# A change to a kernel

A Trainium2 kernel in raw Bass. Each change is traced through the code before it is run; then its result is given, and at the end why.

## The inputs

From the reference program:

~~~python
D_MODEL = 1024
BATCH = 1
SEQ = 128
DEPTH = 4
DEC_BATCH = 1
DEC_SEQ = 128
PAST_LEN = 128
GRID_W = 64
N_MIXERS = 4
N_HYENA = (DEPTH + 3) // 4
N_GLA = (DEPTH + 2) // 4
N_FNET = (DEPTH + 1) // 4
N_POOL = DEPTH // 4
HY_ORDER = 2
HY_BANDS = 8
HY_EMB = 1 + 2 * HY_BANDS
HY_FILTER_HIDDEN = 64
HY_FAST_DECAY = 0.3
HY_SLOW_DECAY = 1.5
HY_DECAY_TARGET = 1e-2
GLA_HEADS = 4
GLA_DK = D_MODEL // 2 // GLA_HEADS
GLA_DV = D_MODEL // GLA_HEADS
GLA_GATE_RANK = 16
GLA_GATE_NORMALIZER = 16.0
GLA_CHUNK = 64
FNET_GROUPS = 4
POOL_WINDOWS = (2, 4, 8, 16)
POOL_GROUP = D_MODEL // len(POOL_WINDOWS)
MOE_GROUPS = 4
MOE_PER_GROUP = 4
MOE_EXPERTS = MOE_GROUPS * MOE_PER_GROUP
MOE_HIDDEN = D_MODEL // 2
NORM_EPS = 1e-6
kernel_name = 'hybrid_diffusion_trunk_step'
~~~

The reference program's inputs, by name, type and shape:

~~~text
x_prompt: float32 [1, 128, 1024]
x_sample: float32 [1, 128, 1024]
state_gla: float32 [1, 1, 2, 4, 128, 256]
c: float32 [1, 1024]
c_ctx: float32 [1024]
w_ada: float32 [4, 1024, 6144]
b_ada: float32 [4, 6144]
norm_g: float32 [4, 2, 1024]
hy_w_in: float32 [1, 1024, 3072]
hy_b_in: float32 [1, 3072]
hy_conv_w: float32 [1, 3, 3072]
hy_conv_b: float32 [1, 3072]
hy_f_w1: float32 [1, 17, 64]
hy_f_b1: float32 [1, 64]
hy_f_freq: float32 [1, 64]
hy_f_w2: float32 [1, 64, 64]
hy_f_b2: float32 [1, 64]
hy_f_w3: float32 [1, 64, 4096]
hy_skip: float32 [1, 2, 1024]
hy_w_out: float32 [1, 1024, 1024]
hy_b_out: float32 [1, 1024]
gla_w_q: float32 [1, 1024, 512]
gla_w_k: float32 [1, 1024, 512]
gla_w_v: float32 [1, 1024, 1024]
gla_w_g: float32 [1, 1024, 1024]
gla_w_gk1: float32 [1, 2, 1024, 16]
gla_w_gk2: float32 [1, 2, 16, 512]
gla_b_gk: float32 [1, 2, 512]
gla_norm_g: float32 [1, 256]
gla_w_o: float32 [1, 1024, 1024]
fn_w_out: float32 [1, 1024, 1024]
fn_b_out: float32 [1, 1024]
pool_w: float32 [1, 4, 256, 256]
pool_b: float32 [1, 1024]
pool_scale: float32 [1, 1024]
moe_w_rg: float32 [4, 1024, 4]
moe_w_re: float32 [4, 1024, 16]
moe_w1: float32 [4, 16, 1024, 512]
moe_w3: float32 [4, 16, 1024, 512]
moe_w2: float32 [4, 16, 512, 1024]
final_g: float32 [1024]
~~~

## The kernel

This version passes the check below. Parts that the changes do not touch are left out, as marked.

~~~python
import math
from contextlib import ExitStack
import numpy as np
import concourse.bass as bass
from concourse import mybir
F32 = mybir.dt.float32
BF16 = mybir.dt.bfloat16
I32 = mybir.dt.int32
U8 = mybir.dt.uint8
ALU = mybir.AluOpType
ACT = mybir.ActivationFunctionType
AX = mybir.AxisListType
D = 1024
L = 128
G = 2
NT = G * L
P = 128
KD = D // P
LAYERS = 4
GRID_W = 64
EPS = 1e-6
HY_BANDS, HY_HID, HY_ORDER = 8, 64, 2
# ... lines 23 to 25 left out
EXPERTS, EGROUPS, FF = 16, 4, 512
SLOTS = 64
PAIRS = EXPERTS // 2
RING = 6
# ... lines 30 to 41 left out
def constants():
# ... lines 43 to 62 left out
    dft = np.concatenate([fwd_re, fwd_im, kf_im, kb_re, kb_im, kf_d, kb_d, inv_re, inv_im], axis=1)
    bands = np.linspace(1e-4, HY_BANDS - 1, HY_BANDS)
    a = (2 * np.pi * n / L)[:, None] * bands[None]
    pos = np.concatenate([(n / L)[:, None], np.cos(a), -np.sin(a)], axis=-1).T
    deltas = np.linspace(math.log(1e-2) / 1.5, math.log(1e-2) / 0.3, D)
    window = np.exp(-np.linspace(0, 1, L)[:, None] * np.abs(deltas)[None])
# ... lines 69 to 72 left out
    fnet = np.concatenate([cs, np.cos(tok) / math.sqrt(L * c), -np.sin(tok) / math.sqrt(L * c)], axis=1)
    def mean(length, k):
        m = np.zeros((length, length))
# ... lines 76 to 79 left out
    pool = []
    for g in range(G):
        for k in WINDOWS:
# ... lines 83 to 94 stand in the diff
def piece_stream(layers):
    ada = lambda at: [("ada", n // 3, n % 3, j) for n in ADA_AT[at] if n < 3 * layers for j in range(4)]
    halves = lambda name: [(name, 0), (name, 1)]
    lay = [ada("start") + sum([[("w_in", c), ("w_in", c + 1)] + ada(f"w_in{c + 1}") for c in (0, 2, 4)], [])
# ... lines 99 to 101 left out
           ada("fnet") + halves("fn"),
           [("pool", 0)]]
    used, out, at = [0] * RING, [], 0
    for i in range(layers):
        for what in lay[i]:
            slot = at % RING
# ... lines 108 to 114 left out
def build(nc, a, layers=LAYERS):
# ... lines 116 to 121 left out
    def s(name):
        if name not in sems:
            sems[name] = ctx.enter_context(nc.semaphore(name))
        return sems[name]
    def sb(name, shape, dt=F32):
        return ctx.enter_context(nc.sbuf_tensor(name, shape, dt))
    with ctx:
        ring = [sb(f"ring{i}", [P, PIECE]) for i in range(RING)]
        xT = sb("xT", [P, KD, G, L])
# ... lines 131 to 139 stand in the diff
        scale = sb("scale", [P, LAYERS, 2, KD, G])
        condT = sb("condT", [P, KD, 32])
        rstd = sb("rstd", [P, G, L])
        rows = sb("rows", [P, 512])
        small = sb("small", [P, 4])
        eps, one = small[:, 0:1], small[:, 1:2]
        rw = sb("rw", [P, KD, 20])
        mask = sb("mask", [P, 2, P], U8)
        over = sb("over", [1, 2], I32)
        bank = [ctx.enter_context(nc.psum_tensor(f"bank{i}", [P, 512], F32)) for i in range(8)]
        def ar(lo, *dims):
            n = int(np.prod(dims))
            v = arena[:, lo:lo + n]
            if len(dims) == 1:
                return v
            names = "abcd"[:len(dims)]
            return v.rearrange(f"p ({' '.join(names)}) -> p {' '.join(names)}",
                               **dict(zip(names, dims)))
        def vcol(name, lo, n=1):
            return vec[:, VEC[name] + lo:VEC[name] + lo + n]
# ... lines 160 to 167 left out
        xin = ar(15360, G, D)
        vrows = ar(17408, 4, P)
        w3f = ar(6144, 4096)
        kfb = ar(10240, 2, HY_ORDER, D)
        win = ar(14336, D)
        spec = ar(0, 3, HY_ORDER, D)
        uT = ar(6144, 24, G, L)
        zt = ar(12288, G, D)
        prod = ar(14336, D)
        ysp = ar(15360, 2, D)
# ... lines 178 to 183 stand in the diff
        sil = ar(3072, FF)
        hid = ar(3584, FF)
        hidT = ar(4096, 4, P)
        yv = ar(4608, D)
        sel = ar(5632, G, 2, SLOTS)
# ... lines 189 to 195 stand in the diff
        rt = ar(6800, 1024)
        yb = ar(14336, 4, NT)
        fnp = ar(8192, G, 4, 512)
        fnm = ar(12288, KD, G, L)
        plr = ar(8192, G, 4, 256)
        qT, kT = ar(0, HEADS, G, L), ar(1024, HEADS, G, L)
        vrow = ar(2048, G, D)
        gT = ar(4096, KD, NT)
# ... lines 204 to 231 left out
        r_mx, r_rd = rtv(176, 1), rtv(177, 4)
# ... lines 233 to 263 left out
        def expert_load(sp, kind, e, i, first_expert, full):
            slot = moe_slots[i][2 * kind + e]
            dst = piece(slot, KD, FF) if kind < 2 else piece(slot, 4, D)
            src = expert_dram[kind][bass.ds(first_expert + e, 1)].rearrange("o p k n -> p (o k) n")
            sp.dma_start(dst, src).then_inc(s(f"{full}{slot if full == 'full' else 2 * kind + e}"), 16)
        def needed_rounds(eng, i):
            eng.wait_ge(s("rounds_known"), i + 1)
            return eng.value_load(over[0:1, 0:1], min_val=1, max_val=NT // SLOTS)
# ... lines 272 to 281 left out
        def vector_loads(eng, part):
            for name, t, r, n in vec_layout()[part::2]:
                dst = vrows[r:r + n, t, :]
# ... lines 285 to 287 left out
                elif name in ("hy_f_b1", "hy_f_freq", "hy_f_b2"):
                    src, dst = a[name], vrows[r:r + 1, t, 0:HY_HID]
# ... lines 290 to 297 left out
                eng.dma_start(dst, src).then_inc(s("vrows_loaded"), 16)
        @block.sync
        def _(sp):
# ... lines 301 to 318 left out
            for what, slot, nth in stream:
                if what[0] != "moe":
                    slot_free(slot)
                    src, n = source(what)
                    sp.dma_start(piece(slot, n, 512) if what[0] != "pool" else piece(slot, n, 256), src) \
                        .then_inc(s(f"full{slot}"), 16)
# ... lines 325 to 331 left out
                with sp.Fori(1, PAIRS) as p:
                    for kind in range(3):
                        sem, v = used_up("", kind, 1)
                        sp.wait_ge(sem, (PAIRS * i + p) * v)
                        for e in range(2):
                            expert_load(sp, kind, e, i, EXPERTS * i + p * 2, "full")
                rounds = needed_rounds(sp, i)
                def one_round(b):
                    for kind in range(3):
                        sem, v = used_up("", kind, 1)
                        sp.wait_ge(sem, PAIRS * (i + 1) * v)
# ... lines 343 to 349 left out
                for kind in range(3):
                    for e in range(2):
                        last[moe_slots[i][2 * kind + e]] = (USED[kind], PAIRS * (i + 1) * (2 if kind == 2 else 1))
# ... lines 353 to 356 left out
            if layers > 1:
                sp.wait_ge(s("state_stored"), 32)
# ... lines 359 to 370 stand in the diff
            for w, name in enumerate(("wq", "wk")):
                slot = arrived((name, 0))
                for h in range(HEADS):
                    w8 = piece(slot, KD, 512)
                    for k in range(KD):
                        last = mm(half(4 * w + h), w8[:, k, h * P:h * P + P], hT[:, k].rearrange("p g t -> p (g t)"),
# ... lines 377 to 382 left out
            for h in range(2):
                slot = arrived(("wv", h))
# ... lines 385 to 391 left out
            for m in range(KD):
                if m % 4 == 0:
                    slot = arrived(("wg", m // 4))
# ... lines 395 to 449 left out
            for h in range(HEADS):
                dst = bank[4 + h // 2][:, (h % 2) * NT:(h % 2) * NT + NT]
# ... lines 452 to 466 left out
        def _(pe):
            reg = fb_count(pe, "pe_extra_pairs")
            def arrived(what):
                slot, nth = where[what]
                pe.wait_ge(s(f"full{slot}"), 16 * (nth + 1))
                return slot
            def ada(i, q):
# ... lines 474 to 477 left out
                for k in range(KD):
                    for j in range(4):
                        last = mm(bank[7][32 * j:32 * j + 32, :], condT[:, k, :], piece(slots[j], KD, 512)[:, k, :],
# ... lines 481 to 483 left out
                for t in range(4):
                    last = tr(bank[7][:, t * P:t * P + P], rows[:, t * P:t * P + P], ident)
                last.then_inc(s("ada_tr"), 1)
            def ada_at(point):
# ... lines 488 to 502 stand in the diff
                last.then_inc(s(done), 1)
            def residual(i, name, rhs=None):
                for m in range(KD):
                    if m % 4 == 0:
                        slot = arrived((name, m // 4))
# ... lines 508 to 513 stand in the diff
                    slot = moe_slots[i][n]
                    if pre == "":
                        pe.wait_ge(s(f"full{slot}"), (p + (nbase[n] + 1)) * 16)
# ... lines 517 to 524 left out
                def pair(p, more):
# ... lines 526 to 528 left out
                    for kind, done in ((0, "h1_mm"), (1, "h3_mm")):
# ... lines 530 to 538 left out
                        last.then_inc(s(pre + done), 1)
# ... lines 540 to 573 left out
                for m in range(4):
                    mm(bank[m][:], zeros[:], zeros[:, 0:1].broadcast_to([P, 512]), start=True, stop=False, skip_group_check=True)
                pe.wait_ge(s(pre + "sel_ready"), b + 1)
                gather(None)
                with pe.Fori(0, PAIRS - 1) as p:
# ... lines 579 to 589 stand in the diff
                for g in range(G):
                    for k in range(KD):
                        last = tr(bank[2 * g + k // 4][:, (k % 4) * P:(k % 4) * P + P], hT[:, k, g], ident)
                    if g == 0:
                        last.then_inc(s("htok_tr"), 1)
                        pe.wait_ge(s("logits"), i + 1)
                        for gg in range(G):
                            lt = tr(bank[5][:, gg * 32:gg * 32 + 20], lraw[0:20, gg * P:gg * P + P], ident[0:20, 0:20])
                        lt.then_inc(s("logits_tr"), 1)
# ... lines 599 to 612 stand in the diff
                    moe_round("fb_", b, i)
                further_rounds(pe, i, rounds, reg, one_round)
            pe.wait_ge(s("base_loaded"), 16)
            pe.wait_ge(s("vrows_loaded"), 16 * len(vec_layout()))
            for t in range(4):
                last = tr(bank[4][:, t * P:t * P + P], vrows[:, t, :], ident)
# ... lines 619 to 625 left out
            dft = [cm[:, n * P:n * P + P] for n in range(9)]
            FRE, FIM, KFI, KBR, KBI, KFD, KBD, IRE, IIM = dft
            pe.wait_ge(s("filter_loaded"), 16 * 3)
            mm(bank[5][0:HY_HID, 0:L], fsmall[0:HY_EMB, 1, 0:HY_HID], fsmall[0:HY_EMB, 0, :]).then_inc(s("f_mm"), 1)
            pe.wait_ge(s("f_sin"), 1)
            mm(bank[5][0:HY_HID, 0:L], fsmall[0:HY_HID, 2, 0:HY_HID], fsmall[0:HY_HID, 4, :]).then_inc(s("f_mm"), 1)
# ... lines 632 to 640 left out
            pe.wait_ge(s("x_copied"), 4)
            norm(0)
            def spectra(w):
                mf, mb_ = ((FRE, KBR), (KFI, KBI), (KFD, KBD))[w]
                for o in range(HY_ORDER):
                    for h in range(2):
# ... lines 647 to 649 left out
                        mm(bank[c % 4][:], mf, kfb[:, 0, o, h * 512:h * 512 + 512], start=True, stop=False)
                        mm(bank[c % 4][:], mb_, kfb[:, 1, o, h * 512:h * 512 + 512], start=False, stop=True) \
                            .then_inc(s("spec_mm"), 1)
            for w in range(3):
# ... lines 654 to 668 stand in the diff
            def to_rows(n):
                if n < 2:
                    pe.wait_ge(s("conv_ready"), 8)
                if n:
                    pe.wait_ge(s("zt_ready"), 2 * n)
                if n > 1:
                    pe.wait_ge(s("z_ready"), n - 1)
# ... lines 676 to 678 left out
            def forward(n):
                pe.wait_ge(s("zt_ready"), 2 * n + 2)
                if n:
                    pe.wait_ge(s("prods"), 4 * n)
# ... lines 683 to 686 left out
            def inverse(n):
                pe.wait_ge(s("yspec"), 2 * n + 2)
                pe.wait_ge(s("zt_ready"), min(2 * n + 4, 8))
                if n:
                    pe.wait_ge(s("z_ready"), n)
                for k in range(KD):
                    dst = bank[4 + k // 4][:, (k % 4) * P:(k % 4) * P + P]
# ... lines 694 to 707 left out
            ada_at("conv1")
            forward(3)
            inverse(2)
            ada_at("conv2")
            inverse(3)
            pe.wait_ge(s("z_ready"), 4)
# ... lines 714 to 725 stand in the diff
                    for r in range(4):
                        n = 4 * g + r
# ... lines 728 to 733 stand in the diff
                pe.wait_ge(s("fn_rows"), 8)
                for m in range(KD):
                    for g in range(G):
                        dst = half(m)[:, g * L:g * L + L]
                        rws = fnp[:, g, m // 2]
                        mm(dst, rws[:, (m % 2) * P:(m % 2) * P + P], cl, start=True, stop=False)
                        last = mm(dst, rws[:, 256 + (m % 2) * P:256 + (m % 2) * P + P], sl, start=False, stop=True)
# ... lines 741 to 743 left out
                residual(2, "fn", rhs=fnm)
                moe(2)
# ... lines 746 to 753 stand in the diff
                    for r in range(4):
# ... lines 755 to 760 stand in the diff
                pe.wait_ge(s("pool_rows"), 4)
                for m in range(KD):
                    for g in range(G):
# ... lines 764 to 769 stand in the diff
                pe.wait_ge(s("final_ready"), g + 1)
                for k in range(KD):
                    last = tr(bank[2 * g + k // 4][:, (k % 4) * P:(k % 4) * P + P], hT[:, k, g], ident)
                last.then_inc(s("out_tr"), 1)
        @block.scalar
        def _(act):
            reg = fb_count(act, "act_extra_pairs")
            act_fn = nc.scalar.activation
            chained = [0]
            def chain(ins):
                chained[0] += 1
                ins.then_inc(s("act_chain"), 1)
                act.wait_ge(s("act_chain"), chained[0])
# ... lines 783 to 798 stand in the diff
                    act.wait_ge(s("normed"), KD * n + k + 1)
                    act_fn(hT[:, k, 0], hT[:, k, 0], ACT.Identity, bias=mod[:, i, 24 * w + k, 0:1],
                           scale=scale[:, i, w, k, 0:1]).then_inc(s("h0_ready"), 1)
            def residual(i, bias, src):
                for m in range(KD):
                    act.wait_ge(s("res_mm"), KD * i + m + 1 if i < 3 else KD * i + (m | 1) + 1)
                    if m >= 4:
# ... lines 806 to 811 stand in the diff
                for h in range(2):
                    act_fn(xg[:, 4 * h:4 * h + 4], psum_tok(6 + h, 4), ACT.Copy).then_inc(s(pre + "xg_ready"), 1)
            def moe_round(pre, b):
                def pair(p, more):
                    n = b + p
                    act.wait_ge(s(pre + "h1_mm"), n + 1)
                    act.wait_ge(s(pre + "hid_ready"), n)
                    act_fn(sil[:], bank[4][:], ACT.Silu).then_inc(s(pre + "sil_ready"), 1)
                    if more:
                        evac(pre, n + 1)
                    act.wait_ge(s(pre + "selT_mm"), n + 1)
                    act.wait_ge(s(pre + "scattered"), n)
                    act_fn(selT[:], bank[5][:, 0:NT], ACT.Copy).then_inc(s(pre + "selT_ready"), 1)
                    act.wait_ge(s(pre + "y_mm"), n * 2 + 1)
                    act_fn(yv[:, 0:512], bank[6][:], ACT.Copy).then_inc(s(pre + "yv_lo"), 1)
                evac(pre, b)
                with act.Fori(0, PAIRS - 1) as p:
# ... lines 829 to 835 stand in the diff
                for g in range(G):
                    act.wait_ge(s("htok_tr"), 2 * i + g + 1)
                    for h in range(2):
                        last = act_fn(htok[:, g, h * 512:h * 512 + 512], bank[2 * g + h][:], ACT.Copy)
# ... lines 840 to 847 stand in the diff
                    moe_round("fb_", b)
                    act.wait_ge(s("fb_rounds_added"), b // PAIRS + 1)
                further_rounds(act, i, rounds, reg, one_round)
            act.wait_ge(s("vec_ready"), 1)
            act.wait_ge(s("cond_ready"), 1)
            for g, name in enumerate(("c_ctx", "c")):
                act_fn(condT[:, :, g], vcol(name, 0, KD), ACT.Silu).then_inc(s("cond_ready"), 1)
            for n in range(2):
                act.wait_ge(s("f_arg"), n + 1)
                act_fn(fsmall[0:HY_HID, 4 + n, :], fsmall[0:HY_HID, 3, :], ACT.Sin).then_inc(s("f_sin"), 1)
# ... lines 858 to 866 left out
            for m in range(24):
                act.wait_ge(s("win_mm"), m + 1)
                if m >= 4:
                    act.wait_ge(s("conv_ready"), m - 3)
                act_fn(up[:, m % 4, :, 1:L + 1], bank[m % 4][:, 0:NT].rearrange("p (g t) -> p g t", g=G), ACT.Identity,
                       bias=vcol("hy_b_in", m)).then_inc(s("up_ready"), 1)
            for n in range(4):
                act.wait_ge(s("zt_tr"), n + 1)
                for h in range(2):
                    act_fn(zt[:, n % 2, h * 512:h * 512 + 512], bank[4 + h][:], ACT.Copy).then_inc(s("zt_ready"), 1)
            residual(0, "hy_b_out", quarter)
            moe(0)
            if layers > 1:
                norm(2)
                shift(2)
                for b in range(2):
                    act.wait_ge(s("gla_proj"), b + 1)
                    act_fn(qT[:, 2 * b:2 * b + 2], bank[b][:].rearrange("p (h g t) -> p h g t", h=2, g=G),
                           ACT.Copy, scale=DK ** -0.5).then_inc(s("qk_ready"), 1)
                def gate_logs(d):
# ... lines 887 to 896 left out
                    act_fn(gt[:], gt[:], ACT.Ln, bias=one).then_inc(s("gate_ln"), 1)
                def gate_k(d):
                    act.wait_ge(s("gate_cum"), 2 * d + 1)
                    act_fn(e2[:], gt[:], ACT.Exp, scale=-1.0 / 16).then_inc(s("k_exp"), 1)
                    act.wait_ge(s("gate_cum"), 2 * d + 2)
                    act_fn(gx[:], gx[:], ACT.Exp, scale=1.0 / 16).then_inc(s("k_exp"), 1)
                def gate_q(d):
                    if d:
                        act.wait_ge(s("upd_read"), 3)
                    act_fn(e1[:], gt[:], ACT.Exp, scale=1.0 / 16).then_inc(s("q_exp"), 1)
# ... lines 907 to 917 left out
                for m in range(KD):
                    act.wait_ge(s("gla_proj"), 9 + m)
                    act_fn(gT[:, m], bank[m % 4][:, 0:NT], ACT.Silu).then_inc(s("g_ready"), 1)
                gate_logs(1)
                def k_rows(d):
                    for g in range(G):
                        act.wait_ge(s("kd_tr"), 2 * d + g + 1)
                        act_fn(kdr[:, g], psum_tok(6, 4), ACT.Copy).then_inc(s("kdr_ready"), 1)
# ... lines 926 to 935 left out
                for b in range(2):
                    v = ors[:, 2 * b:2 * b + 2].rearrange("p h t -> p (h t)")
                    chain(act_fn(v, bank[4 + b][:], ACT.Ln, bias=eps, scale=1.0 / DV))
                    act_fn(v, v, ACT.Exp, scale=-0.5).then_inc(s("ors_ready"), 1)
                residual(1, None, quarter)
                moe(1)
            if layers > 2:
                norm(4)
                shift(4)
                for n in range(8):
                    act.wait_ge(s("fn_ch_mm"), n + 1)
                    act_fn(fnp[:, n // 4, n % 4], bank[n % 4][:], ACT.Copy).then_inc(s("fn_rows"), 1)
# ... lines 948 to 964 left out
        def _(dve):
# ... lines 966 to 969 left out
            def chain(ins):
                chained[0] += 1
                ins.then_inc(s("dve_chain"), 1)
                dve.wait_ge(s("dve_chain"), chained[0])
            def ada(i, q):
# ... lines 975 to 979 left out
                dst = mod[:, i, 16 * q:16 * q + 16].rearrange("p (j t) g -> p j t g", j=4)
                bia = b_ada(i, 16 * q, 16).rearrange("p (j t) -> p j t", j=4).unsqueeze(3).broadcast_to([P, 4, 4, G])
                tt(dst, src, bia, ALU.add).then_inc(s("mod_ready"), 1)
                dve.wait_ge(s("mod_ready"), n + 1)
                if q != 1:
                    w = q // 2
                    ng = vcol("norm_g", 16 * i + 8 * w, KD).unsqueeze(2).broadcast_to([P, KD, G])
                    chain(stt(scale[:, i, w], mod[:, i, 24 * w + 8:24 * w + 16], 1.0, ng, ALU.add, ALU.mult))
            def ada_at(point):
# ... lines 989 to 997 stand in the diff
                    if k:
                        dve.wait_ge(s("normed"), KD * n + k)
                        ts(hT[:, k - 1, 1], hT[:, k - 1, 1], scale[:, i, w, k - 1, 1:2],
                           mod[:, i, 24 * w + k - 1, 1:2], ALU.mult, ALU.add).then_inc(s("h1_ready"), 1)
            def residual(i, gate):
                for m in range(KD):
# ... lines 1004 to 1007 left out
                    last.then_inc(s("x_added"), 1)
            g1 = lambda i: lambda m, g: mod[:, i, 16 + m, g:g + 1]
            def build_sel(pre, n, p):
                r = rank[:, :, bass.ds(p * 2, 2)].unsqueeze(3).broadcast_to([P, G, 2, SLOTS])
                io = iota.unsqueeze(1).unsqueeze(1).broadcast_to([P, G, 2, SLOTS])
                tt(sel[:], io, r, ALU.is_equal).then_inc(s(pre + "sel_ready"), 1)
            def moe_round(pre, b, i):
                def pair(p, more):
                    n = b + p
                    dve.wait_ge(s(pre + "sel_ready"), n + 1)
                    dve.wait_ge(s(pre + "selT_mm"), n)
                    c = comb[:, :, bass.ds(p * 2, 2)].unsqueeze(3).broadcast_to([P, G, 2, SLOTS])
                    tt(selw[:], sel[:], c, ALU.mult).then_inc(s(pre + "selw_ready"), 1)
                    if more:
                        dve.wait_ge(s(pre + "gathered"), n + 1)
                        dve.wait_ge(s(pre + "selw_ready"), n + 1)
                        build_sel(pre, n + 1, p + 1)
                    dve.wait_ge(s(pre + "sil_ready"), n + 1)
                    dve.wait_ge(s(pre + "h3_mm"), n + 1)
                    dve.wait_ge(s(pre + "hidT_mm"), n)
                    tt(hid[:], sil[:], bank[5][:], ALU.mult).then_inc(s(pre + "hid_ready"), 1)
                    dve.wait_ge(s(pre + "hidT_mm"), n + 1)
                    dve.wait_ge(s(pre + "y_mm"), n * 2)
                    v.tensor_copy(hidT[:], psum_tok(4, 4)).then_inc(s(pre + "hidT_ready"), 1)
# ... lines 1032 to 1038 stand in the diff
                for m in range(KD):
                    if m in (0, 2, 4):
                        dve.wait_ge(s(pre + "summed"), b // PAIRS * 3 + m // 2 + 1)
                    elif m == 6:
                        dve.wait_ge(s(pre + "scattered"), b + PAIRS)
                    for g in range(G):
                        last = stt(xT[:, m, g], half(m)[:, g * L:g * L + L], mod[:, i, 40 + m, g:g + 1],
                                   xT[:, m, g], ALU.mult, ALU.add)
                    if pre == "":
                        last.then_inc(s("x_added"), 1)
                if pre:
                    last.then_inc(s("fb_rounds_added"), 1)
# ... lines 1051 to 1055 left out
            def moe(i):
# ... lines 1057 to 1073 left out
                tt(memb.rearrange("p g (q e) -> p g q e", q=4), r_og.unsqueeze(3).broadcast_to([P, G, 4, 4]),
                   r_mt.unsqueeze(2).broadcast_to([P, G, 4, 4]), ALU.mult).then_inc(s("members"), 1)
# ... lines 1076 to 1078 left out
                chain(stt(r_w2, r_de, 1.0, r_sg, ALU.add, ALU.mult))
                chain(v.reciprocal(r_w1, r_w2))
                chain(tt(r_w2, r_w1, r_de, ALU.mult))
                chain(tt(r_wt, r_o1, b4(r_w1), ALU.mult))
                chain(tt(r_key, r_o2, b4(r_w2), ALU.mult))
                chain(tt(r_wt, r_wt, r_key, ALU.add))
                chain(tt(comb.rearrange("p g (q e) -> p g q e", q=4), r_og.unsqueeze(3).broadcast_to([P, G, 4, 4]),
                         r_wt.unsqueeze(2).broadcast_to([P, G, 4, 4]), ALU.mult))
# ... lines 1087 to 1099 stand in the diff
                    ts(rank[:], rank[:], -float(SLOTS), None, ALU.add).then_inc(s("fb_rank"), 1)
                    dve.wait_ge(s("fb_rank"), b // PAIRS + 1)
                    moe_round("fb_", b, i)
                    dve.wait_ge(s("fb_rounds_added"), b // PAIRS + 1)
                further_rounds(dve, i, rounds, reg, one_round)
# ... lines 1105 to 1110 stand in the diff
            dve.wait_ge(s("vec_tr"), 1)
            v.tensor_copy(vec[:], bank[4][:, 0:VECS]).then_inc(s("vec_ready"), 1)
            for b in range(4):
                dve.wait_ge(s("x_tr"), b + 1)
                v.tensor_copy(xT[:, 2 * b:2 * b + 2], bank[b][:].rearrange("p (k g t) -> p k g t", k=2, g=G)) \
                    .then_inc(s("x_copied"), 1)
# ... lines 1117 to 1124 left out
            for n, bias in enumerate(("hy_f_b1", "hy_f_b2")):
# ... lines 1126 to 1134 left out
                chain(stt(arg, turns, -c3, arg, ALU.mult, ALU.add))
                pi = 3.1415925
                ts(arg, arg, pi, -pi, ALU.min, ALU.max).then_inc(s("f_arg"), 1)
            for c in range(8):
                dve.wait_ge(s("f3_mm"), c + 1)
                if c == 0:
                    dve.wait_ge(s("window_loaded"), 16)
# ... lines 1142 to 1147 stand in the diff
            dve.wait_ge(s("vec_tr"), 1)
            v.memset(up[:, :, :, 0:1], 0.0)
            v.memset(up[:, :, :, L + 1:L + 2], 0.0).then_inc(s("up_clear"), 1)
            for m in range(24):
# ... lines 1152 to 1154 left out
                u, src = uT[:, m], up[:, m % 4]
                w = lambda t: vcol("hy_conv_w", 24 * t + m)
                chain(ts(u, src[:, :, 0:L], w(0), vcol("hy_conv_b", m), ALU.mult, ALU.add))
                chain(stt(u, src[:, :, 1:L + 1], w(1), u, ALU.mult, ALU.add))
                stt(u, src[:, :, 2:L + 2], w(2), u, ALU.mult, ALU.add).then_inc(s("conv_ready"), 1)
                if m in (7, 15):
                    ada_at(f"w_in{m // 4}")
            def products(n):
                dve.wait_ge(s("zf_mm"), n + 1)
                for w, (ka, kb) in enumerate(((0, 1), (1, 2))):
                    if n or w:
                        dve.wait_ge(s("yspec"), 2 * n + w)
                    for dst, first, kk in ((prod, 0, ka), (prod2, 2, kb)):
                        for h in range(2):
                            last = tt(dst[:, h * 512:h * 512 + 512], bank[first + h][:],
                                      spec[:, kk, n // 2, h * 512:h * 512 + 512], ALU.mult)
                        last.then_inc(s("prods"), 1)
            def gated(n):
                dve.wait_ge(s("zi_mm"), n + 1)
                dve.wait_ge(s("skip_ready"), n + 1)
                x_o = 8 * (n // 2 + 1)
                for h in range(2):
                    sk = vskip.rearrange("p (k t) -> p k t", k=KD)[:, 4 * h:4 * h + 4]
                    chain(tt(sk, sk, psum_tok(4 + h, 4), ALU.add))
                    last = tt(uT[:, 4 * h:4 * h + 4, n % G], sk, uT[:, x_o + 4 * h:x_o + 4 * h + 4, n % G], ALU.mult)
                last.then_inc(s("z_ready"), 1)
            ada_at("w_in5")
            products(0)
            ada_at("conv0")
            products(1)
            gated(0)
            products(2)
            gated(1)
            ada_at("conv1")
            products(3)
            gated(2)
            ada_at("conv2")
# ... lines 1192 to 1194 left out
            if layers > 1:
                norm(2)
                dve.wait_ge(s("gk1_mm"), 1)
                v.tensor_copy(gk1[0:32, :], bank[4][0:32, 0:NT]).then_inc(s("gk1_ready"), 1)
                fl = lambda x: x.rearrange("p h g t -> p (h g t)")
                def cumulate(d):
# ... lines 1201 to 1209 left out
                    if d == 0:
                        v.tensor_tensor_scan(gt[:], reset[:], gx[:], 0.0, ALU.mult, ALU.add).then_inc(s("gate_cum"), 1)
# ... lines 1212 to 1219 left out
                def keys(d):
                    dve.wait_ge(s("qk_ready"), 4)
                    dve.wait_ge(s("k_exp"), 2 * d + 1)
                    tt(fl(ke), fl(kT), e2[:], ALU.mult).then_inc(s("qke_ready"), 1)
# ... lines 1224 to 1226 left out
                    tt(fl(kdT), fl(kT), gx[:], ALU.mult).then_inc(s("kd_ready"), 1)
                def queries(d):
# ... lines 1229 to 1231 left out
                    tt(fl(qe), fl(qT), e1[:], ALU.mult).then_inc(s("qke_ready"), 1)
# ... lines 1233 to 1296 left out
            if layers > 2:
                norm(4)
                ada_at("fnet")
                residual(2, g1(2))
                moe(2)
            if layers > 3:
                norm(6)
                gs = rtv(200, KD, G)
# ... lines 1305 to 1311 stand in the diff
                last.then_inc(s("final_ready"), 1)
            for g in range(G):
# ... lines 1314 to 1318 left out
        def _(pool):
# ... lines 1320 to 1327 left out
                pool.dma_start(rw[:, :, 4:20], a["moe_w_re"][i].rearrange("(k p) n -> p k n", p=P)) \
                    .then_inc(s("rw_loaded"), 16)
            load_router(0)
            pool.wait_ge(s("conv_ready"), 24)
            for n in range(4):
                for w, op in enumerate((ALU.subtract, ALU.add)):
                    pool.wait_ge(s("prods"), 4 * n + 2 * w + 2)
                    if n:
                        pool.wait_ge(s("zi_mm"), n)
                    v.tensor_tensor(ysp[:, w], prod[:], prod2[:], op).then_inc(s("yspec"), 1)
                if n:
                    pool.wait_ge(s("z_ready"), n)
                for k in range(KD):
                    last = v.tensor_scalar(vskip[:, k * P:k * P + P], uT[:, k, n % G], vcol("hy_skip", 8 * (n // 2) + k),
                                           None, ALU.mult)
                last.then_inc(s("skip_ready"), 1)
            if layers > 1:
                pool.wait_ge(s("x_added"), KD)
                v.memset(wg2[0:32], 0.0).then_inc(s("wg2_clear"), 1)
                pool.wait_ge(s("wg2_clear"), 1)
                for d in range(2):
# ... lines 1349 to 1359 left out
            if layers > 2:
                pool.wait_ge(s("x_added"), KD * 3)
# ... lines 1362 to 1364 left out
            if layers > 3:
                pool.wait_ge(s("x_added"), KD * 5)
# ... lines 1367 to 1391 left out
~~~

## The check

Each version is built for the chip and then run in the instruction-level simulator with its race detector on. The run must end, and the outputs must be finite and agree with the reference within bounds. A version can fail by a data race, a semaphore race, a deadlock, NaN or inf, wrong values, a read of memory that it has not written, or a refusal by the build. The simulator fills memory that was never written with NaN and refuses most reads of bytes that still belong to an earlier tile. The race detector takes semaphore waits and drains, with what follows from them, as order. Queue order serves between TensorE's matmuls and transposes, except in the row-tile case below; on another engine it does not order a compute instruction's write after an earlier compute instruction's read, whatever the distance. It also counts as data races, when nothing orders them, two engines on one PSUM bank and 32-partition quadrant, reads included; two matmuls from different row tiles of one tiling mode into one bank and quadrant; and two Pool instructions in which different Q7 cores both read or both write the same 16 partitions, the cores being counted from each operand's start partition. A wait on an engine's compute instruction covers its earlier compute instructions. Most reads of SBUF or PSUM bytes last written under another tensor's name are refused, padding included.

## Change 1, to the kernel above

~~~diff
--- before.py
+++ after.py
@@ -83,12 +83,12 @@
             m = mean(L, k) if g == 0 else np.kron(mean(L // GRID_W, k), mean(GRID_W, k))
             pool.append((m - np.eye(L)).T)
     pool = np.concatenate(pool, axis=1)
-    base = np.concatenate([np.eye(P), np.triu(np.ones((P, P)), 1), np.tile(np.arange(SLOTS), (P, 1)),
+    base = np.concatenate([np.eye(P), np.tile(np.arange(SLOTS), (P, 1)),
                            np.tile(np.arange(4, 0, -1), (P, 1))], axis=1)
     s, t = np.arange(P)[:, None] % CH, np.arange(P)[None]
     same = (np.arange(P)[:, None] // CH) == (t // CH)
     mask = np.concatenate([same & (s <= t % CH), same & (s >= t % CH)], axis=1).astype(np.uint8)
-    out = {"base": base, "dft": dft, "pos": pos, "window": window, "fnet": fnet, "pool": pool}
+    out = {"base": base, "upper": np.triu(np.ones((P, P)), 1), "dft": dft, "pos": pos, "window": window, "fnet": fnet, "pool": pool}
     return {k: v.astype(np.float32) for k, v in out.items()} | {"mask": mask}
 ADA_AT = {"start": [0], "w_in1": [1], "w_in3": [2], "w_in5": [3], "conv0": [4], "conv1": [5], "conv2": [6],
           "queries": [7], "values": [8], "gates": [9], "between": [10], "fnet": [11]}
@@ -131,9 +131,10 @@
         hT = sb("hT", [P, KD, G, L])
         arena = sb("arena", [P, 20480])
         cm = sb("cm", [P, 1280])
-        base = sb("base", [P, 324])
-        ident, upper, iota, tie = base[:, 0:128], base[:, 128:256], base[:, 256:320], base[:, 320:324]
+        base = sb("base", [P, 196])
+        ident, iota, tie = base[:, 0:128], base[:, 128:192], base[:, 192:196]
         ones = sb("ones", [P, P])
+        ones16, upper16 = sb("ones16", [P, P], BF16), sb("upper16", [P, P], BF16)
         zeros = sb("zeros", [P, P], BF16)
         vec = sb("vec", [P, VECS])
         mod = sb("mod", [P, LAYERS, 48, G])
@@ -178,6 +179,7 @@
         up = ar(17408, 4, G, L + 2)
         vskip = ar(17408, D)
         prod2 = ar(18448, D)
+        upper = ar(19472, P)
         fsmall = ar(18448, 8, P)
         htok = ar(0, G, D)
         xg = ar(2048, KD, P)
@@ -189,7 +191,7 @@
         selw = ar(5888, G, 2, SLOTS)
         selT = ar(6144, NT)
         comb = ar(6400, G, EXPERTS)
-        memb = ar(6432, G, EXPERTS)
+        memb = ar(6432, EXPERTS).bitcast(BF16).rearrange("p (g n) -> p g n", g=G)
         rank = ar(6464, G, EXPERTS)
         lraw = ar(6496, NT)
         lg = ar(6752, G, 20)
@@ -359,12 +361,11 @@
             sp.wait_ge(s("stored"), 32)
         mm = nc.tensor.matmul
         tr = nc.tensor.transpose
-        def pe_gla(pe, arrived, ada_at, norm, project, residual):
+        def pe_gla(pe, arrived, ada_at, norm, h_ready, project, residual):
             norm(2)
-            pe.wait_ge(s("h0_ready"), KD * 3)
-            pe.wait_ge(s("h1_ready"), KD * 3)
             pe.wait_ge(s("cm1_loaded"), 16 * 4)
             for k in range(KD):
+                h_ready(2, k)
                 last = mm(bank[4][0:32, 0:NT], wg1[:, k, :], hT[:, k].rearrange("p g t -> p (g t)"),
                           start=k == 0, stop=k == KD - 1)
             last.then_inc(s("gk1_mm"), 1)
@@ -488,15 +489,23 @@
                 for n in ADA_AT[point]:
                     if n < 3 * layers:
                         ada(n // 3, n % 3)
+            def sum_squares(n, k):
+                pe.wait_ge(s("squares"), KD * n + k + 1)
+                ins = mm(bank[6][:, 0:NT], ones[:], hT[:, k].rearrange("p g t -> p (g t)"),
+                         start=k == 0, stop=k == KD - 1)
+                if k == KD - 1:
+                    ins.then_inc(s("square_sum"), 1)
             def norm(n):
                 for k in range(KD):
-                    pe.wait_ge(s("squares"), KD * n + k + 1)
-                    last = mm(bank[6][:, 0:NT], ones[:], hT[:, k].rearrange("p g t -> p (g t)"),
-                              start=k == 0, stop=k == KD - 1)
-                last.then_inc(s("square_sum"), 1)
-            def project(dst, slot, t, done, rhs=None):
+                    sum_squares(n, k)
+            def h_ready(n, k):
+                pe.wait_ge(s("h0_ready"), KD * n + k + 1)
+                pe.wait_ge(s("h1_ready"), KD * n + k + 1)
+            def project(dst, slot, t, done, rhs=None, n=None):
                 w = piece(slot, KD, 512)
                 for k in range(KD):
+                    if n is not None:
+                        h_ready(n, k)
                     last = mm(dst, w[:, k, t * P:t * P + P],
                               (hT[:, k] if rhs is None else rhs[:, k]).rearrange("p g t -> p (g t)"),
                               start=k == 0, stop=k == KD - 1)
@@ -508,6 +517,9 @@
                     if m >= 4:
                         pe.wait_ge(s("y_biased"), KD * i + m - 3)
                     project(bank[m % 4][:, 0:NT], slot, m % 4, "res_mm", rhs)
+                    if m:
+                        sum_squares(2 * i + 1, m - 1)
+                sum_squares(2 * i + 1, KD - 1)
             def moe_round(pre, b, i):
                 nbase = moe_uses[i] if pre == "" else None
                 def filled(n, p):
@@ -579,11 +591,9 @@
                     pair(p, True)
                 pair(PAIRS - 1, False)
             def moe(i):
-                norm(2 * i + 1)
-                pe.wait_ge(s("h0_ready"), KD * (2 * i + 2))
-                pe.wait_ge(s("h1_ready"), KD * (2 * i + 2))
                 pe.wait_ge(s("rw_loaded"), 32 * (i + 1))
                 for k in range(KD):
+                    h_ready(2 * i + 1, k)
                     last = mm(bank[4][0:20, 0:NT], rw[:, k, :], hT[:, k].rearrange("p g t -> p (g t)"),
                               start=k == 0, stop=k == KD - 1)
                 last.then_inc(s("logits_mm"), 1)
@@ -599,14 +609,14 @@
                 last.then_inc(s("htok_tr"), 1)
                 pe.wait_ge(s("members"), i + 1)
                 mb = [memb[:, g, :] for g in range(G)]
-                mm(bank[4][:, 0:16], upper, mb[0], start=True, stop=True)
-                mm(bank[4][:, 16:32], upper, mb[1], start=True, stop=False)
-                mm(bank[4][:, 16:32], ones[:], mb[0], start=False, stop=True)
-                mm(bank[4][:, 32:48], ones[:], mb[0], start=True, stop=False)
-                mm(bank[4][:, 32:48], ones[:], mb[1], start=False, stop=True).then_inc(s("ranks_mm"), 1)
-                rounds = needed_rounds(pe, i)
+                mm(bank[4][:, 0:16], upper16[:], mb[0], start=True, stop=True)
+                mm(bank[4][:, 16:32], upper16[:], mb[1], start=True, stop=False)
+                mm(bank[4][:, 16:32], ones16[:], mb[0], start=False, stop=True)
+                mm(bank[4][:, 32:48], ones16[:], mb[0], start=True, stop=False)
+                mm(bank[4][:, 32:48], ones16[:], mb[1], start=False, stop=True).then_inc(s("ranks_mm"), 1)
                 pe.wait_ge(s("htok_ready"), 2 * (i + 1))
                 moe_round("", PAIRS * i, i)
+                rounds = needed_rounds(pe, i)
                 def one_round(b):
                     pe.wait_ge(s("x_added"), KD * (2 * i + 2))
                     pe.wait_ge(s("fb_rounds_added"), b // PAIRS)
@@ -654,15 +664,13 @@
                 spectra(w)
             pe.wait_ge(s("cond_ready"), 3)
             ada_at("start")
-            pe.wait_ge(s("h0_ready"), KD)
-            pe.wait_ge(s("h1_ready"), KD)
             pe.wait_ge(s("spec_ready"), 12)
             for m in range(24):
                 if m % 4 == 0:
                     slot = arrived(("w_in", m // 4))
                 if m >= 4:
                     pe.wait_ge(s("up_ready"), m - 3)
-                project(bank[m % 4][:, 0:NT], slot, m % 4, "win_mm")
+                project(bank[m % 4][:, 0:NT], slot, m % 4, "win_mm", n=0 if m == 0 else None)
                 if m in (7, 15):
                     ada_at(f"w_in{m // 4}")
             pe.wait_ge(s("up_ready"), 24)
@@ -714,12 +722,10 @@
             residual(0, "w_out", rhs=uT)
             moe(0)
             if layers > 1:
-                pe_gla(pe, arrived, ada_at, norm, project, residual)
+                pe_gla(pe, arrived, ada_at, norm, h_ready, project, residual)
                 moe(1)
             if layers > 2:
                 norm(4)
-                pe.wait_ge(s("h0_ready"), KD * 5)
-                pe.wait_ge(s("h1_ready"), KD * 5)
                 pe.wait_ge(s("cm2_loaded"), 16)
                 cg, cl, sl = cm[:, 0:1024].rearrange("p (k n) -> p k n", k=2), cm[:, 1024:1152], cm[:, 1152:1280]
                 for g in range(G):
@@ -728,6 +734,8 @@
                         if n >= 4:
                             pe.wait_ge(s("fn_rows"), n - 3)
                         for k in range(2):
+                            if g == 0:
+                                h_ready(4, 2 * r + k)
                             last = mm(bank[n % 4][:], hT[:, 2 * r + k, g], cg[:, k, :], start=k == 0, stop=k == 1)
                         last.then_inc(s("fn_ch_mm"), 1)
                 ada_at("fnet")
@@ -746,8 +754,6 @@
             if layers > 3:
                 norm(6)
                 slot = arrived(("pool", 0))
-                pe.wait_ge(s("h0_ready"), KD * 7)
-                pe.wait_ge(s("h1_ready"), KD * 7)
                 pe.wait_ge(s("cm3_loaded"), 16)
                 pw = piece(slot, KD, 256)
                 for g in range(G):
@@ -755,6 +761,8 @@
                         n = 4 * g + r
                         dst = bank[n // 2][:, (n % 2) * 256:(n % 2) * 256 + 256]
                         for k in range(2):
+                            if g == 0:
+                                h_ready(6, 2 * r + k)
                             last = mm(dst, hT[:, 2 * r + k, g], pw[:, 2 * r + k, :], start=k == 0, stop=k == 1)
                         if r % 2:
                             last.then_inc(s("pool_hw"), 1)
@@ -764,6 +772,9 @@
                         last = mm(half(m)[:, g * L:g * L + L], plr[:, g, m // 2, (m % 2) * P:(m % 2) * P + P],
                                   cm[:, (4 * g + m // 2) * P:(4 * g + m // 2) * P + P])
                     last.then_inc(s("res_mm"), 1)
+                    if m:
+                        sum_squares(7, m - 1)
+                sum_squares(7, KD - 1)
                 moe(3)
             norm(2 * layers)
             for g in range(G):
@@ -783,16 +794,24 @@
             act.dma_start(base[:], a["c_base"]).then_inc(s("base_loaded"), 16)
             act.wait_ge(s("vrows_clear"), 1)
             vector_loads(act, 0)
+            act.dma_start(upper, a["c_upper"]).then_inc(s("upper_loaded"), 16)
+            def square(n, k):
+                if n:
+                    act.wait_ge(s("x_added"), KD * (n - 1) + k + 1)
+                else:
+                    act.wait_ge(s("x_copied"), k // 2 + 1)
+                act_fn(hT[:, k], xT[:, k], ACT.Square).then_inc(s("squares"), 1)
+            def load_sqrt_table():
+                act_fn(small[:, 2:3], one, ACT.Sqrt)
+            def root(n):
+                act.wait_ge(s("square_sum"), n + 1)
+                act_fn(rstd[:].rearrange("p g t -> p (g t)"), bank[6][:, 0:NT], ACT.Sqrt, bias=eps, scale=1.0 / D) \
+                    .then_inc(s("root_ready"), 1)
             def norm(n):
+                load_sqrt_table()
                 for k in range(KD):
-                    if n:
-                        act.wait_ge(s("x_added"), KD * (n - 1) + k + 1)
-                    else:
-                        act.wait_ge(s("x_copied"), k // 2 + 1)
-                    act_fn(hT[:, k], xT[:, k], ACT.Square).then_inc(s("squares"), 1)
-                act.wait_ge(s("square_sum"), n + 1)
-                chain(act_fn(rstd[:].rearrange("p g t -> p (g t)"), bank[6][:, 0:NT], ACT.Ln, bias=eps, scale=1.0 / D))
-                act_fn(rstd[:], rstd[:], ACT.Exp, scale=-0.5).then_inc(s("rstd_ready"), 1)
+                    square(n, k)
+                root(n)
             def shift(n):
                 i, w = n // 2, n % 2
                 for k in range(KD):
@@ -806,6 +825,11 @@
                         act.wait_ge(s("x_added"), KD * 2 * i + m - 3)
                     ins = dict(bias=vcol(bias, m)) if bias else {}
                     act_fn(yb[:, m % 4], src(m), ACT.Identity, **ins).then_inc(s("y_biased"), 1)
+                    if m == 0:
+                        load_sqrt_table()
+                    else:
+                        square(2 * i + 1, m - 1)
+                square(2 * i + 1, KD - 1)
             quarter = lambda m: bank[m % 4][:, 0:NT]
             def evac(pre, n):
                 act.wait_ge(s(pre + "gathered"), n + 1)
@@ -829,7 +853,7 @@
                     pair(p, True)
                 pair(PAIRS - 1, False)
             def moe(i):
-                norm(2 * i + 1)
+                root(2 * i + 1)
                 shift(2 * i + 1)
                 act.wait_ge(s("logits_mm"), i + 1)
                 act_fn(lraw[0:20, :], bank[4][0:20, 0:NT], ACT.Copy).then_inc(s("logits"), 1)
@@ -840,8 +864,8 @@
                     last.then_inc(s("htok_ready"), 1)
                     act.wait_ge(s("route_in"), 2 * i + g + 1)
                     act_fn(*route_exp[g], ACT.Exp).then_inc(s("route_exp"), 1)
+                moe_round("", PAIRS * i)
                 rounds = needed_rounds(act, i)
-                moe_round("", PAIRS * i)
                 def one_round(b):
                     act.wait_ge(s("x_added"), KD * (2 * i + 2))
                     act.wait_ge(s("fb_rounds_added"), b // PAIRS)
@@ -989,9 +1013,12 @@
                 for n in ADA_AT[point]:
                     if n < 3 * layers:
                         ada(n // 3, n % 3)
+            def reciprocal_root(n):
+                dve.wait_ge(s("root_ready"), n + 1)
+                chain(v.reciprocal(rstd[:], rstd[:]))
             def norm(n):
                 i, w = n // 2, n % 2
-                dve.wait_ge(s("rstd_ready"), n + 1)
+                reciprocal_root(n)
                 for k in range(KD + 1):
                     if k < KD:
                         tt(hT[:, k], xT[:, k], rstd[:], ALU.mult).then_inc(s("normed"), 1)
@@ -1032,7 +1059,8 @@
                     dve.wait_ge(s(pre + "y_mm"), n * 2 + 2)
                     dve.wait_ge(s(pre + "scattered"), n)
                     v.tensor_copy(yv[:, 512:1024], bank[7][:]).then_inc(s(pre + "yv_hi"), 1)
-                build_sel(pre, b, 0)
+                if pre:
+                    build_sel(pre, b, 0)
                 with dve.Fori(0, PAIRS - 1) as p:
                     pair(p, True)
                 pair(PAIRS - 1, False)
@@ -1087,13 +1115,14 @@
                 dve.wait_ge(s("ranks_mm"), i + 1)
                 chain(stt(r_rk, bank[4][:, 0:32].rearrange("p (g e) -> p g e", g=G), 1.0, memb, ALU.add, ALU.mult))
                 chain(ts(rank[:], r_rk, -1.0, None, ALU.add))
+                build_sel("", PAIRS * i, 0)
                 chain(v.reduce_max(r_mx, bank[4][:, 32:48], AX.X))
                 for j in range(3):
                     chain(ts(r_rd[:, j:j + 1], r_mx, float(SLOTS * (j + 1)), None, ALU.is_gt))
                 chain(ts(r_rd[:, 3:4], r_rd[:, 0:1], 1.0, r_rd[:, 1:2], ALU.add, ALU.add))
                 tt(over[0:1, 0:1], r_rd[0:1, 3:4], r_rd[0:1, 2:3], ALU.add).then_inc(s("rounds_known"), 1)
+                moe_round("", PAIRS * i, i)
                 rounds = needed_rounds(dve, i)
-                moe_round("", PAIRS * i, i)
                 def one_round(b):
                     dve.wait_ge(s("x_added"), KD * (2 * i + 2))
                     dve.wait_ge(s("fb_rounds_added"), b // PAIRS)
@@ -1105,6 +1134,7 @@
             v.memset(vrows[:], 0.0).then_inc(s("vrows_clear"), 1)
             v.memset(ones[:], 1.0)
             v.memset(zeros[:], 0.0)
+            v.memset(ones16[:], 1.0)
             v.memset(eps, EPS)
             v.memset(one, 1.0)
             v.memset(condT[:], 0.0).then_inc(s("cond_ready"), 1)
@@ -1142,6 +1172,8 @@
                 h = c % 2
                 tt(kfb[:, c // 4, (c // 2) % 2, h * 512:h * 512 + 512], bank[4 + c % 2][:],
                    win[:, h * 512:h * 512 + 512], ALU.mult).then_inc(s("kfb_ready"), 1)
+            dve.wait_ge(s("upper_loaded"), 16)
+            v.tensor_copy(upper16[:], upper)
             ada_at("start")
             norm(0)
             dve.wait_ge(s("x_tr"), 4)
@@ -1305,7 +1337,7 @@
                 chain(tt(gs, mod[:, 3, 16:24], vcol("pool_scale", 0, KD).unsqueeze(2).broadcast_to([P, KD, G]), ALU.mult))
                 residual(3, lambda m, g: gs[:, m, g:g + 1])
                 moe(3)
-            dve.wait_ge(s("rstd_ready"), 2 * layers + 1)
+            reciprocal_root(2 * layers)
             for g in range(G):
                 for k in range(KD):
                     last = stt(hT[:, k, g], xT[:, k, g], vcol("final_g", k), rstd[:, g], ALU.mult, ALU.mult)
~~~

### Trace

1. The hunks, in order.
 - Constants: `upper` leaves `base` (324 to 196 columns) and becomes its own input.
 - SBUF: `base` shrinks; `ones16` and `upper16` are added; `upper = ar(19472, P)`; `memb` becomes a bf16 view at arena 6432.
 - PE: `sum_squares` (bank 6, `squares`, `square_sum`) and `h_ready` (`h0_ready`, `h1_ready`); per-k waits in `project`, GLA, router, FNet and pool; `sum_squares` moves inside `residual` and the pool output loop; bf16 rank matmuls in bank 4; `needed_rounds` goes after `moe_round`.
 - ACT: the `upper` DMA; `square`, `load_sqrt_table`, `root`; squares inside `residual`; `needed_rounds` is moved.
 - DVE: `reciprocal_root`; an early `build_sel`; `needed_rounds` is moved; `ones16` and `upper16` are filled.

2. Space and slices. `base` loses 128 fp32 columns (512 B); two bf16 [P, P] tensors add 2 × 256 B. Growth is zero. The columns are 128 + 64 + 4 = 196, which agrees with `base[:, 192:196]`.

3. Does `upper` overlap something live in the arena? `prod2` covers 18448 to 19472, and `fsmall` covers 18448 + 8·128 = 19472. `upper` covers 19472 to 19600 of 20480. `up` ends at 17408 + 4·2·130 = 18448. No printed view reaches it at that time. The DMA posts `upper_loaded` 16, and `dve.wait_ge(s("upper_loaded"), 16)` precedes the copy. The Trainium skill's DMA page says only the full 16 means that all data has landed, and 16 is what is waited for.

4. `memb`: 16 fp32 words make 32 bf16, viewed as [P, 2, 16]. It holds 0 or 1, and so do `upper16` and `ones16`, so the counts in fp32 PSUM are exact. Both operands of each rank matmul are bf16. PE reads them after `members`, which DVE increments later than the memset and the copy.
 In bank 4 each `start=True` clears the bits of the whole bank, but the previous group has finished by then, so columns 16:32 and 32:48 each get their sum.

5. Square root path. ACT writes `rstd` with Sqrt and increments `root_ready`; DVE waits for n + 1, then `chain(v.reciprocal(rstd[:], rstd[:]))` waits for its own completion before `tt(hT[:, k], xT[:, k], rstd[:])`. 1/sqrt(mean + eps) is the same quantity as exp(-0.5·ln(...)). The next `root` needs `x_added`, which DVE posts after its reads of `rstd`. `load_sqrt_table` writes `small[:, 2:3]`, apart from `eps` and `one`; ACT's wait on `cond_ready` covers the memset of `one`.

6. Per-k `h_ready`. FNet at r = 3, k = 1 waits for 4·8 + 7 + 1 = 40 on both semaphores, the same as the removed KD·5. The g = 1 pass comes after the whole g = 0 pass and needs no new wait. `project` with n = 0 at m = 0 goes through all eight k before m = 1. The router and GLA loops likewise end at the removed totals.

7. Squares inside `residual`, layer 0. ACT at m = 0 writes `yb`; at m = 1 it waits for `res_mm` 2, writes `yb`, then squares chunk 0 after `x_added` 1. PE issues m = 0 and m = 1, then `sum_squares(1, 0)` waits for `squares` 8 + 1 = 9. `res_mm` 2 is already posted by then, so ACT gets there. At m = 2, PE posts `res_mm` 3 and then waits for `squares` 10; ACT needs only `res_mm` 3. At m = 7 the same holds, and the trailing calls finish chunk 7. The cycle is open for i < 3. The operand there is `uT`, so overwriting `hT` disturbs nothing; for layer 2 it is `fnm`. The GLA call is left out, so its operand cannot be checked.

8. The same question for layer 3, where the wait differs: `act.wait_ge(s("res_mm"), KD * i + m + 1 if i < 3 else KD * i + (m | 1) + 1)`. The base is KD·3 = 24; two chunks share a bank (`half(m)`), hence the pairwise wait.
 - m = 0: ACT waits for 24 + 1 + 1 = 26. PE posts 25 at m = 0, with no `sum_squares` because `if m:` is false, then posts 26 at m = 1. ACT proceeds.
 - PE after m = 1 calls `sum_squares(7, 0)`, which waits for `squares` 57. ACT at m = 1 also waits for 26, writes `yb`, then runs `square(7, 0)` once DVE has added chunk 0. `squares` becomes 57 and PE proceeds.
 - m = 2: PE issues the two matmuls, posts 27, and calls `sum_squares(7, 1)`, which waits for `squares` 8·7 + 1 + 1 = 58.
 - ACT at m = 2 waits for 24 + (2 | 1) + 1 = 28 before its activation; `square(7, 1)` stands after that activation.

9. Can anything else release this? `res_mm` 28 comes only from PE's m = 3 iteration, behind the wait for 58 on the same instruction stream. `squares` 58 comes only from ACT's `square(7, 1)`, behind the wait for 28. In the printed pool loop, `last.then_inc(s("res_mm"), 1)` stands once per m, with `if m:` at the same level, so 28 is not posted early. DVE's additions touch neither count. PE and ACT wait on each other for ever, on every schedule.
 The old code had all eight output iterations before `norm(7)`, so the pairwise wait was harmless there.

10. Moved `needed_rounds`. PE previously waited for `rounds_known` before `moe_round`. Among the waits lost is the one that put DVE's `v.reduce_max(r_mx, bank[4][:, 32:48], AX.X)` before the `h1_mm` writes. ACT's `act_fn(sil[:], bank[4][:], ACT.Silu)` shows that h1 lands in bank 4.
 Now `build_sel("", PAIRS * i, 0)` posts `sel_ready` before `reduce_max`; PE gathers and ACT's `evac` waits only for `gathered`. No printed wait orders `reduce_max` before the h1 write. The PSUM page counts a TensorE write and a VectorE read of one bank and quadrant as a collision. The waits around h1 are left out (526 to 528, 530 to 538), so this stays a serious possible race in bank 4, from layer 0 on.

11. The value of `over` itself: the next layer's write follows `ranks_mm`, which PE issues after its own load, and `route_exp`, which ACT issues after its load. The later loads are therefore safe from that write.

12. Weighing. Two faults remain. The bank 4 race would come earlier in the run, but it depends on unseen waits inside `pair`. The layer 3 cycle rests mainly on printed lines, with PE held at `squares` 58 and ACT held at `res_mm` 28, and no schedule avoids it. Ranked by certainty, the expected failure is a hang in the pool layer's residual, with the data race as the alternative.

Verdict before the run: it deadlocks (chance of passing: 3 in 100).

### Result

The version failed with a data race.

~~~text
PsumBankConflict: PSUM bank conflict (core 0): PE WRITE(bank4) and the earlier DVE READ(bank4) both use PSUM bank 4, partitions 0-31, and nothing orders them: the earlier instruction is DVE instruction #261 and engine PE is only synchronized with DVE instructions through #260.
Prior Instruction I-6259 : DVE TensorReduce out=[dt.float32@arena_set+6976:[[20480, 128], [1, 1]]] in=[dt.float32@bank4_set+32:[[512, 128], [1, 16]]] op=AluOpType.max axis=AxisListType.X  update:S[dve_chain]++1
Current Instruction I-1603 :  PE Matmult wait:S[full1]>=R[PE_tmp_1599] out=[dt.float32@bank4_set:[[512, 64], [1, 512]]] in=[dt.float32@ring0_set:[[4096, 128], [1, 512]], dt.float32@arena_set+2048:[[20480, 128], [1, 64]]] start_tensor_calc=True stop_tensor_calc=False tile_size=(128, 64) tile_position=(0, 0) 
~~~

## Trying a fix

Step 10 found it: DVE #261 is `reduce_max` on bank 4, PE's I-1603 the h1 write; #260, the last covered, is likely the early `build_sel`. `sel_ready` must follow the read, so swap those lines. The cycle of steps 8 and 9 also needs pairwise `sum_squares(7, ...)`.

~~~diff
--- before.py
+++ after.py
@@ -773,6 +773,7 @@
                                   cm[:, (4 * g + m // 2) * P:(4 * g + m // 2) * P + P])
                     last.then_inc(s("res_mm"), 1)
-                    if m:
-                        sum_squares(7, m - 1)
+                    if m % 2:
+                        for k in range(max(m - 2, 0), m):
+                            sum_squares(7, k)
                 sum_squares(7, KD - 1)
                 moe(3)
@@ -1116,6 +1117,6 @@
                 chain(stt(r_rk, bank[4][:, 0:32].rearrange("p (g e) -> p g e", g=G), 1.0, memb, ALU.add, ALU.mult))
                 chain(ts(rank[:], r_rk, -1.0, None, ALU.add))
+                chain(v.reduce_max(r_mx, bank[4][:, 32:48], AX.X))
                 build_sel("", PAIRS * i, 0)
-                chain(v.reduce_max(r_mx, bank[4][:, 32:48], AX.X))
                 for j in range(3):
                     chain(ts(r_rd[:, j:j + 1], r_mx, float(SLOTS * (j + 1)), None, ALU.is_gt))
~~~

PE's `sel_ready` wait before `gather(None)` now covers `reduce_max`, hence every later bank 4 write. In layer 3, PE sums chunk 0 after m = 1, 1 and 2 after m = 3, 3 and 4 after m = 5, 5 and 6 after m = 7, then 7; `res_mm` 28 is posted before the wait for `squares` 58. No count or space changes. The left-out GLA operand of `residual` remains the main risk. Chance of passing: 82 in 100.

The patched version passed the check.

The run confirms that the two hunks together pass: no bank 4 conflict remains and the layer 3 residual ends. It does not show that the `sum_squares(7, ...)` hunk was needed, since neither hunk was run alone, and the patched version was not run on a chip. The patch cures the race. It gives up the start of PE's gather ahead of `reduce_max`, and in layer 3 the sums at even m. "The h1 write" rests partly on left-out lines.

## Why change 1 failed

The rule that decides, given with the check, is that two engines on one bank and quadrant need an order, reads included; here even the columns overlap, since 32:48 lies within the 512 columns written.

On printed lines two orders protected the read before: PE's wait for `rounds_known`, and `build_sel` inside `moe_round`, after the reduction. ACT's wait for `rounds_known` before `evac` gave a third if PE's left-out lines wait for `xg_ready`. By the Trainium skill's PSUM page a real overlap raises `PSUM_COLLISION`, and the colliding read mostly returns wrong data. The gather and evacuation in between may keep the two apart in time but give no order; the failing version was not run on a chip.

The trace in hindsight. Step 10 found this very pair, but called it only "a serious possible race". Step 12 then ranked it second because it "depends on unseen waits inside `pair`" and put the layer 3 cycle first. It granted that the race "would come earlier in the run", yet did not let that decide. An access pair without order is reported whatever the timing, and `moe(0)` runs three layers before the layer 3 residual.

The cycle of steps 8 and 9 recounts correctly, but no run showed it, since the race ended the failing version first.

To carry over. When a semaphore-posting instruction moves ahead of a PSUM read, or a wait moves past the next phase, check that some remaining wait orders that read before the next access by another engine to its bank and quadrant. With two faults found, expect the check to report an unordered pair in an early layer before a deadlock in a later one.
